# A change to a kernel

A Trainium2 kernel in Tile. Each change is traced through the code before it is run; then its result is given, and at the end why.

## The inputs

From the reference program:

~~~python
D_MODEL = 1024
BATCH = 1
SEQ = 256
DEPTH = 1
HEAD_DIM = 64
D_MIX = D_MODEL
MOBA_HEADS = (D_MIX // 2) // HEAD_DIM
NSA_HEADS = (D_MIX // 2) // HEAD_DIM
NSA_KV_GROUPS = 2
MOBA_BLOCK = 256
MOBA_TOPK = 3
MOBA_QCHUNK = 32
NSA_CMP_LEN = 32
NSA_CMP_STRIDE = 16
NSA_CMP_HIDDEN = 256
NSA_SLC_BLOCK = 64
NSA_SLC_TOPN = 16
NSA_WINDOW = 512
NSA_QCHUNK = 64
NSA_N_GATES = 3
REL_BUCKETS = 32
REL_MAX_EXACT = REL_BUCKETS // 2
REL_MAX_DIST = 128
N_BIAS_HEADS = MOBA_HEADS + NSA_HEADS
D_FF = 2816
RMS_EPS = 1e-6
PROJ_SIZES = (MOBA_HEADS * HEAD_DIM,) * 3 + (NSA_HEADS * HEAD_DIM,) + (NSA_KV_GROUPS * HEAD_DIM,) * 6 + (NSA_HEADS * NSA_N_GATES,)
D_IN_PROJ = sum(PROJ_SIZES)
PROJ_SPLITS = tuple(int(s) for s in np.cumsum(PROJ_SIZES)[:-1])
MIX_WIDTH = D_MODEL
PLE_DIM = 256
DA_WIDTH = MIX_WIDTH // 2
DA_HEADS = 4
DA_V_DIM = DA_WIDTH // DA_HEADS
DA_HEAD_DIM = DA_V_DIM // 2
ROT_DIM = DA_HEAD_DIM // 4
ROPE_THETA = 500000.0
Q_BLOCK = 128
HG_HEADS = 4
CHUNK = 64
def setup_inputs(seed=0):
    out = dict(first_inputs(seed))
    for name, value in second_inputs(seed + 1).items():
        if name != "x":
            out[name + "_2"] = value
    return out
def setup_inputs(seed=0):
    import zlib
    import numpy as np
    out = dict(_drawn_inputs(seed))
    spreads = {}
    factors = {'cmp_pos_k': 3.38,
     'lam_q1_2': 6.765,
     'lam_k1_2': 5.739,
     'lam_q2_2': 174.272,
     'hg_lb_gamma_2': 3.766,
     'hg_norm_g_2': 2.847,
     'ffn_conv_b_2': 6.377,
     'norm_ple_g_2': 21.254,
     'lam_k2_2': 64.0,
     'da_subln_g_2': 3.359,
     'norm_ffn_g_2': 2.862}
    for name, (base, spread) in spreads.items():
        noise = np.random.default_rng([zlib.crc32(name.encode()), seed]).standard_normal(out[name].shape)
        drawn = base * np.exp(spread * noise) if base else spread * noise
        out[name] = jnp.asarray(drawn.astype(out[name].dtype))
    for name, factor in factors.items():
        out[name] = (out[name] * factor).astype(out[name].dtype)
    return out
~~~

## The kernel

This version passes the check below. Parts that the changes do not touch are left out, as marked.

~~~python
import math
import numpy as np
import concourse.bacc as bacc
import concourse.bass as bass
import concourse.tile as tile
from concourse import mybir
from concourse.bass_utils import run_bass_kernel_spmd
F32 = mybir.dt.float32
F32R = mybir.dt.float32r
I32 = mybir.dt.int32
U8 = mybir.dt.uint8
AF = mybir.ActivationFunctionType
ALU = mybir.AluOpType
AX = mybir.AxisListType
PSUM = bass.MemoryType.PSUM
DRAM = bass.MemoryType.DRAM
P = 128
S = 256
D = 1024
KD = D // P
DFF = 2816
KF = DFF // P
NEG = -1e30
EPS = 1e-6
LATE = 3
NL, W_HD, W_HL, W_HX = 2, 3, 4, 2
W_C = 5, 2, 6, 5
W_M = 1, 2, 0
W_D = 1, 2, 1, 5, 4
ORDER2 = [("d", 0), ("v", 0), ("v", 1), ("d", 1), ("g", 0), ("g", 1)]
OUT2 = [0, 1, 4, 5, 6, 7, 2, 3]
SHARE = [5, 5, 5]
NG, NS, NT, NO = 4, 2, 1, 1
RM = 33
LEVELS = (1, 2, 4, 8, 16, 32, 64)
GAINS = ["norm_ffn1", "norm_mix", "norm_ffn2", "norm_final", "norm_mix_g_2", "norm_ffn_g_2", "norm_ple_g_2",
         "final_norm_g_2"]
C_GAIN = 0
C_CW = C_GAIN + 8 * len(GAINS)
C_CB = C_CW + 3 * KF
C_GAMMA = C_CB + KF
C_POS = C_GAMMA + 16
C_END = C_POS + 32
R_LAM = 0
R_SUB = 256
R_HGN = 384
R_FREQ = 512
R_END = 520
def _pieces(w):
    k, n = w.shape
    return np.ascontiguousarray(w.reshape(k // P, P, n // 256, 256).transpose(1, 2, 0, 3)).reshape(P, -1)
def _kt(w):
    k, n = w.shape
    return np.ascontiguousarray(w.reshape(k // P, P, n).transpose(1, 0, 2)).reshape(P, -1)
def _col(v):
    return np.asarray(v).reshape(-1, P).T
def _bucket(d):
    n = np.maximum(d, 0)
    nf = np.maximum(n, 1).astype(np.float32)
    large = 16 + (np.log(nf / np.float32(16)) / np.float32(math.log(8.0)) * np.float32(16)).astype(np.int32)
    return np.where(n < 16, n, np.minimum(large, 31))
def _onehot(d):
    r = np.where(d >= 0, _bucket(d), 32)
    return (np.arange(33)[:, None] == r[None, :]).astype(np.float32)
# ... lines 65 to 67 left out
    oh = _onehot(255 - i)
# ... lines 69 to 91 left out
    qb = w[:, 1536:2048].reshape(D, 2, 4, 64).transpose(0, 2, 1, 3).reshape(D, 512)
# ... lines 93 to 99 left out
    rb = g["rel_bias"]
# ... lines 101 to 114 left out
class Net:
    def __init__(self, tc, I, out, tap=None):
        self.tc, self.nc, self.I, self.out = tc, tc.nc, I, out
        self.tap = tap or (lambda name, ap: None)
        self.npiece = 0
        self.lanes = {}
        self.busy = False
        self.share = SHARE[0]
    def weave(self, lane, *gens):
        self.lanes.setdefault(lane, [1, []])[1].extend(gens)
    def tick(self):
        for lane in self.lanes.values():
            lane[0] -= 1
            if lane[0] <= 0 and lane[1]:
                self.advance(lane)
    def advance(self, lane):
        while lane[1]:
            w = next(lane[1][0], None)
            if w is not None:
                lane[0] = w
                return
            lane[1].pop(0)
    def finish(self, *names):
        for n in names:
            while self.lanes[n][1]:
                self.advance(self.lanes[n])
    def t2(self, name, dt=F32, cols=512):
        return self.p_t2.tile([P, cols], dt, tag="t2", name=name)
    def small(self, cols, name):
        return self.p_sm.tile([P, cols], F32, tag="small", name=name)
    def pg(self, name):
        return self.p_ps.tile([P, 512], F32, tag="g", name=name, bufs=NG)
    def pa(self, name, tag="s"):
        bufs = {"s": NS, "t": NT, "o": NO}[tag]
        return self.p_ps.tile([P, 512], F32, tag=tag, name=name, bufs=bufs)
    def piece(self, name, off, n=2048, parts=1):
        nc = self.nc
        raw = self.p_raw.tile([P, n], F32, tag="raw", name="raw")
        hi = self.p_hi.tile([P, n], F32R, tag="hi", name="hi")
        lo = self.p_lo.tile([P, n], F32R, tag="lo", name="lo")
        self.npiece += 1
        def load(a, b):
            nc.sync.dma_start(out=raw[:, a:b], in_=self.I[name][:, off + a:off + b])
        def split(a, b):
            nc.scalar.copy(hi[:, a:b], raw[:, a:b])
            cut = a + (b - a) * int(self.share) // 8 // 256 * 256
            if cut > a:
                nc.vector.tensor_sub(lo[:, a:cut], raw[:, a:cut], hi[:, a:cut].bitcast(F32))
            if cut < b:
                nc.gpsimd.tensor_sub(lo[:, cut:b], raw[:, cut:b], hi[:, cut:b].bitcast(F32))
        W = hi.rearrange("p (k c) -> p k c", c=256), lo.rearrange("p (k c) -> p k c", c=256)
# ... lines 166 to 171 left out
    def wide(self, name, j, parts=1):
        return self.piece(name, j * KD * 256, parts=parts)
    def mm3(self, ps, W, X, c0, k, kx, start, stop):
        wh, wl = W
        xh, xl = X
        mm = self.nc.tensor.matmul
        mm(ps, lhsT=wh[:, k, c0:c0 + P], rhs=xh[:, kx, :], start=start, stop=False)
        mm(ps, lhsT=wh[:, k, c0:c0 + P], rhs=xl[:, kx, :], start=False, stop=False)
        mm(ps, lhsT=wl[:, k, c0:c0 + P], rhs=xh[:, kx, :], start=False, stop=stop)
    def gemm_b(self, W, X, name, kt=KD, mid=None):
        ps = self.pg(name)
        for k in range(kt):
            if k == 5 and mid:
                next(mid)
            for m in range(2):
                self.mm3(ps[:, m * S:(m + 1) * S], W, X, m * P, k, k, k == 0 and m == 0, k == kt - 1 and m == 1)
            self.tick()
        return ps
    def gemm_a(self, W, X, name, kt=KD):
        ps = self.pg(name)
        mm = self.nc.tensor.matmul
        wh, wl = W
        xh, xl = X
        for k in range(kt):
            for tt in range(2):
                o = ps[:, tt * S:(tt + 1) * S]
                ts = slice(tt * P, (tt + 1) * P)
                mm(o, lhsT=xh[:, k, ts], rhs=wh[:, k, :], start=(k == 0 and tt == 0), stop=False)
                mm(o, lhsT=xh[:, k, ts], rhs=wl[:, k, :], start=False, stop=False)
                mm(o, lhsT=xl[:, k, ts], rhs=wh[:, k, :], start=False, stop=(k == kt - 1 and tt == 1))
            self.tick()
        return ps
    def next_in(self):
        xh = self.p_x.tile([P, KD, S], F32R, tag="xh", name="xh", bufs=1)
        xl = self.p_x.tile([P, KD, S], F32R, tag="xl", name="xl", bufs=1)
        return xh, xl
    def put_in(self, X, j, xj, gain):
        xh, xl = X
        g = self.gain(gain, j)
        self.nc.scalar.mul(xh[:, j, :], xj, g)
        self.nc.vector.scalar_tensor_tensor(xl[:, j, :], in0=xj, scalar=g, in1=xh[:, j, :].bitcast(F32),
                                            op0=ALU.mult, op1=ALU.subtract)
    def gain(self, name, j):
        c = C_GAIN + 8 * GAINS.index(name) + j
        return self.cols[:, c:c + 1]
    def sq_add(self, acc, xpair):
        nc = self.nc
        sq = self.t2("sq")
        nc.scalar.activation(sq, xpair, AF.Square)
        if acc is None:
            return sq
        r = self.t2("sqa")
        nc.vector.tensor_add(r, acc, sq)
        return r
# ... lines 226 to 238 left out
    def mean_col(self, acc, name):
        nc = self.nc
        pn = self.sum_col(acc)
        ms = self.small(2, name)
        nc.vector.tensor_scalar(ms, pn[:, 0:2], scalar1=1.0 / D, scalar2=EPS, op0=ALU.mult, op1=ALU.add)
        return ms
    def rsqrt(self, ms, n, name):
        r = self.small(n, name)
        self.nc.gpsimd.tensor_tensor(r, ms, self.mhalf[:, 0:n], op=ALU.pow)
        return r
    def bcast_ps(self, rc):
        nc = self.nc
        pb = self.pa("pb", "t")
        dg = self.p_w.tile([P, 2, P], F32, tag="dg", name="dg", bufs=1)
        nc.vector.tensor_mul(dg, self.ident[:, None, :].to_broadcast([P, 2, P]),
                             rc[:, :, None].to_broadcast([P, 2, P]))
        nc.tensor.matmul(pb[:, 0:S], lhsT=self.ones, rhs=dg.rearrange("p a b -> p (a b)"), start=True, stop=True)
        return pb
    def bcast(self, rc, name):
        nc = self.nc
        pb = self.bcast_ps(rc)
        rb = self.p_x.tile([P, 512], F32, tag="rb", name=name, bufs=2)
        nc.scalar.copy(rb.rearrange("p (a b) -> p a b", a=2), pb[:, None, 0:S].to_broadcast([P, 2, S]))
        return rb
    def norm(self, acc):
        rc = self.rsqrt(self.mean_col(acc(), "ms"), 2, "rc")
        yield
        yield rc, self.bcast(rc, "rb")
    def setup(self):
        nc, I = self.nc, self.I
        p = self.p_c
        self.x = self.p_x.tile([P, KD, S], F32, tag="x", name="x", bufs=1)
        self.cols = p.tile([P, C_END], F32, name="cols")
        nc.sync.dma_start(out=self.cols, in_=I["cols"])
        self.ones = p.tile([P, P], F32, name="ones")
        nc.vector.memset(self.ones, 1.0)
        self.mhalf = p.tile([P, 4], F32, name="mhalf")
        nc.vector.memset(self.mhalf, -0.5)
        warm = self.small(4, "warm")
        nc.scalar.activation(warm, self.mhalf, AF.Square)
    def setup_late(self):
        nc, I = self.nc, self.I
        p = self.p_c
        ld = nc.sync.dma_start
        cid = p.tile([P, 256], F32, name="cid")
        ld(out=cid, in_=I["c_ident"])
        self.ident, self.vmask = cid[:, 0:P], cid[:, P:256]
    def setup_rest(self):
        nc, I = self.nc, self.I
        p = self.p_c
        ld = nc.sync.dma_start
        self.rows = p.tile([P, R_END], F32, name="rows")
        ld(out=self.rows, in_=bass.AP(tensor=I["rows"].tensor, offset=I["rows"].offset, ap=[[0, P], [1, R_END]]))
        self.level = p.tile([P, len(LEVELS), 2, P], U8, name="level")
        self.w2 = p.tile([P, 2, 2, 64], F32, name="w2")
        ld(out=self.w2, in_=I["cmp_w2"].rearrange("p (e j c) -> p e j c", e=2, j=2))
        self.wg = p.tile([P, KD * 24], F32, name="wg")
        ld(out=self.wg, in_=I["w_in_g"])
    def setup_bias(self):
        nc, I = self.nc, self.I
        p = self.p_w
        rb = p.tile([33, 16], F32, tag="rbt", name="rbt", bufs=1)
        nc.vector.memset(rb[32:33, :], NEG)
        nc.sync.dma_start(out=rb[0:32, :], in_=I["rel_bias"])
        oh = [self.t2("oh") for _ in range(3)]
# ... lines 304 to 308 left out
        d1 = self.p_d.tile([16, 512], F32, name="d1")
        d3 = self.p_d.tile([8, 16 * RM], F32, name="d3")
        ps = self.pa("pbias")
# ... lines 312 to 322 left out
    def load_bias(self, pair):
        t = self.t2("toep")
        d = self.d1
        self.nc.sync.dma_start(out=t.rearrange("p (h c) -> p h c", h=2), in_=bass.AP(
            tensor=d.tensor, offset=d.offset + pair * 1024, ap=[[1, P], [512, 2], [1, S]]))
        return t
    def setup_rope(self):
        nc, I = self.nc, self.I
        p = self.p_c
        pi = p.tile([P, 2], I32, name="pi")
        nc.sync.dma_start(out=pi, in_=I["pos"])
        pf = p.tile([P, 2], F32, name="pf")
        nc.vector.tensor_copy(pf, pi)
        ang = p.tile([P, 16], F32, name="ang")
# ... lines 337 to 343 left out
        for shift in (0.25, 0.0):
            k = p.tile([P, 16], F32, name=f"kk{shift}")
            u = p.tile([P, 16], F32, name=f"uu{shift}")
            r = p.tile([P, 16], F32, name=f"rr{shift}")
# ... lines 348 to 356 left out
            s = p.tile([P, 2, 8], F32, name=f"cs{shift}")
            nc.scalar.activation(s.rearrange("p a b -> p (a b)"), r, AF.Sin)
            self.rope.append(s)
    def setup_small(self):
        nc = self.nc
        p = self.p_c
        pr = p.tile([P, 2, 64], F32, name="lampr")
        lam = self.rows[:, R_LAM:R_LAM + 256].rearrange("p (a b c) -> p a b c", a=2, b=2)
        nc.vector.tensor_mul(pr, lam[:, :, 0, :], lam[:, :, 1, :])
        sm = p.tile([P, 2], F32, name="lamsm")
        nc.vector.tensor_reduce(sm, pr, axis=AX.X, op=ALU.add)
        ex = p.tile([P, 2], F32, name="lamex")
        nc.scalar.activation(ex, sm, AF.Exp)
        nl = p.tile([P, 1], F32, name="nlam")
        nc.vector.tensor_sub(nl, ex[:, 1:2], ex[:, 0:1])
        self.nlam = p.tile([P, 1], F32, name="nlam2")
        nc.vector.tensor_scalar_sub(self.nlam, nl, 0.2)
        gm = self.cols[:, C_GAMMA:C_GAMMA + 16].rearrange("p (d e h) -> p d e h", d=2, e=2)
        m = p.tile([P, 2, 4], F32, name="gmax")
        nc.vector.tensor_max(m, gm[:, :, 0, :], gm[:, :, 1, :])
        e = p.tile([P, 2, 2, 4], F32, name="gexp")
# ... lines 378 to 380 left out
        s = p.tile([P, 2, 4], F32, name="gsum")
        nc.vector.tensor_add(s, e[:, 0], e[:, 1])
        nc.vector.reciprocal(s, s)
        self.lb = p.tile([P, 2, 4], F32, name="lb")
        nc.vector.tensor_mul(self.lb, e[:, 0], s)
        self.oml = p.tile([P, 2, 4], F32, name="oml")
# ... lines 387 to 392 left out
        self.subg = p.tile([P, P], F32, name="subg")
        nc.vector.tensor_scalar_mul(self.subg, self.rows[:, R_SUB:R_SUB + P], 1.0 - (0.8 - 0.6))
    def ffn(self, X, stat, wg, wu, wd, alpha, done, conv=False, first=None, aside=None):
        nc = self.nc
        self.share = SHARE[0]
        rb = None
        hh, hl = [], []
        late = 5
        def finish(c, pg, pu):
            t = self.t2("ft")
            nc.vector.tensor_mul(t, pg, rb)
# ... lines 404 to 417 left out
        for c in range(KF // 2):
            parts = 2 if first and c < 3 else 1
            G, U = first if first and c == 0 else (self.wide(wg, c, parts), self.wide(wu, c, parts))
            pg, pu = self.pg("pgate"), self.pg("pup")
            for k in range(KD):
                if c * KD + k == late:
                    next(stat)
                if c * KD + k == late + LATE:
                    rb = next(stat)[1]
                    for w in wait:
                        finish(*w)
                for W, ps in ((G, pg), (U, pu)):
                    for m in range(2):
                        self.mm3(ps[:, m * S:(m + 1) * S], W, X, m * P, k, k, k == 0 and m == 0,
                                 k == KD - 1 and m == 1)
            if rb is None:
                wait.append((c, pg, pu))
            else:
                finish(c, pg, pu)
            if c in (aside or {}):
                aside[c]()
        for mp in range(4):
            ps = self.pg("pdown")
            k = 0
            for n in (8, 8, 6):
                W = self.piece(wd, (mp * KF + k) * 256, n * 256)
# ... lines 444 to 449 left out
    def conv(self, a, c):
        nc = self.nc
        o = self.t2("fc")
        for m in range(2):
            j = 2 * c + m
            w = lambda i: self.cols[:, C_CW + 3 * j + i:C_CW + 3 * j + i + 1]
            am, om = a[:, m * S:(m + 1) * S], o[:, m * S:(m + 1) * S]
            nc.scalar.activation(om, am, AF.Identity, bias=self.cols[:, C_CB + j:C_CB + j + 1], scale=w(1))
            nc.vector.scalar_tensor_tensor(om[:, 1:S], in0=am[:, 0:S - 1], scalar=w(0), in1=om[:, 1:S],
                                           op0=ALU.mult, op1=ALU.add)
            nc.vector.scalar_tensor_tensor(om[:, 0:S - 1], in0=am[:, 1:S], scalar=w(2), in1=om[:, 0:S - 1],
                                           op0=ALU.mult, op1=ALU.add)
        return o
    def residual(self, gain):
        nc = self.nc
        def done(mp, ps, alpha):
            if mp == 0:
                done.X, done.acc = self.next_in(), None
            xp = self.x[:, 2 * mp:2 * mp + 2, :]
            xf = xp.rearrange("p a b -> p (a b)")
            if alpha == 1.0:
                nc.vector.tensor_add(xf, ps, xf)
            else:
                nc.vector.scalar_tensor_tensor(xf, in0=ps, scalar=alpha, in1=xf, op0=ALU.mult, op1=ALU.add)
            for j in range(2):
                self.put_in(done.X, 2 * mp + j, xp[:, j, :], gain)
            done.acc = self.sq_add(done.acc, xf)
        return done
    def out_proj(self, name, O, order, done, need=None):
        for r in range(2):
            js = (2 * r, 2 * r + 1)
            pcs = [self.wide(name, j) for j in js]
            pss = [self.pg("pout") for _ in js]
            head, tail = (order[:6], order[6:]) if r == 0 else ([], order)
            def step(k, W, ps, start, stop):
                if need:
                    need(k)
                for m in range(2):
                    self.mm3(ps[:, m * S:(m + 1) * S], W, O[k // 2], m * P, k, k % 2, start and m == 0, stop and m == 1)
                self.tick()
            for n, k in enumerate(head):
                for W, ps in zip(pcs, pss):
                    step(k, W, ps, n == 0, False)
            for j, W, ps in zip(js, pcs, pss):
                for n, k in enumerate(tail):
                    step(k, W, ps, not head and n == 0, n == len(tail) - 1)
                done(j, ps, 1.0)
    def split(self, dst, src):
        self.nc.scalar.copy(dst[0], src)
        self.nc.vector.tensor_sub(dst[1], src, dst[0].bitcast(F32))
    def split_q(self, dst, i, po):
        v = [d[:, i, :].rearrange("p (a b) -> p a b", a=2) for d in dst]
        self.split(v, self.view(po, P - 1, [P, 2], [-1, P]))
    def attn_map(self, q, k, bias, gate, pv):
        nc = self.nc
        s = self.pa("s_ps")
        nc.tensor.matmul(s[:, 0:P], lhsT=q[:, 0:P], rhs=k[:, 0:P], start=True, stop=True)
        nc.tensor.matmul(s[:, P:384], lhsT=q[:, P:S], rhs=k[:, 0:S], start=True, stop=True)
        lg = self.p_w.tile([P, 384], F32, tag="lg", name="lg", bufs=2)
        e = self.p_w.tile([P, 384], F32, tag="ee", name="ee", bufs=3)
        nm = self.small(2, "nm")
        den = self.small(2, "den")
        rng = (slice(0, P), slice(P, 384))
        for i, (sl, bs) in enumerate(zip(rng, (bias[:, P:S], bias[:, 0:S]))):
            nc.vector.tensor_tensor_reduce(lg[:, sl], s[:, sl], bs, op0=ALU.add, op1=ALU.min, scale=-1.0,
                                           scalar=1e20, accum_out=nm[:, i:i + 1])
            nc.scalar.activation(e[:, sl], lg[:, sl], AF.Exp, bias=nm[:, i:i + 1], scale=-1.0,
                                 accum_out=den[:, i:i + 1])
        nc.vector.reciprocal(den, den)
        for i, sl in enumerate(rng):
            if gate is None:
                nc.vector.tensor_scalar_mul(e[:, sl], e[:, sl], den[:, i:i + 1])
            else:
                nc.vector.tensor_scalar(e[:, sl], e[:, sl], scalar1=den[:, i:i + 1], scalar2=gate(i), op0=ALU.mult,
                                        op1=ALU.mult)
        yield
        pt = self.pa("pt_ps", "t")
        for i in range(3):
            nc.tensor.transpose(pt[:, i * P:(i + 1) * P], e[:, i * P:(i + 1) * P], self.ident)
        r = self.p_w.tile([P, 384], F32, tag="pt", name="pt", bufs=3)
        nc.vector.tensor_copy(r, pt[:, 0:384])
        yield
        pv(r)
    def pipeline(self, chains, waits):
        prev = None
        for c in chains:
            if isinstance(c, int):
                yield c
                continue
            next(c)
            yield waits[0]
            if prev:
                yield from self.rest(prev, waits)
            prev = c
        yield from self.rest(prev, waits)
    @staticmethod
    def rest(c, waits):
        next(c)
        yield waits[1]
        next(c, None)
        if waits[2]:
            yield waits[2]
    def pv(self, po, v0, v1, pt, start, stop):
        nc = self.nc
        nc.tensor.matmul(po[:, 0:S], lhsT=v0, rhs=pt[:, 0:S], start=start, stop=False)
        nc.tensor.matmul(po[:, P:S], lhsT=v1, rhs=pt[:, S:384], start=False, stop=stop)
    def evac_b(self, ps, rb, name):
        t = self.t2(name)
        self.nc.vector.tensor_mul(t, ps, rb)
        return t.rearrange("p (a b) -> p a b", a=2)
    def evac_q(self, ps, rb, name):
        t = self.t2(name)
        self.nc.vector.scalar_tensor_tensor(
            self.view(t, P - 1, [P, 4], [-1, P]), in0=ps.rearrange("p (a b) -> p a b", a=4), scalar=0.125,
            in1=rb.rearrange("p (a b) -> p a b", a=4), op0=ALU.mult, op1=ALU.mult)
        return t.rearrange("p (a b) -> p a b", a=2)
    def evac_a(self, ps, rc, name):
        t = self.t2(name)
        for tt in range(2):
            self.nc.scalar.mul(t[:, tt * S:(tt + 1) * S], ps[:, tt * S:(tt + 1) * S], rc[:, tt:tt + 1])
        return t.rearrange("p (a b) -> p a b", a=2)
    def blocks(self, ps, e, rb, pos):
        nc = self.nc
        c2 = self.t2("c2")
        c3 = c2.rearrange("p (g t) -> p g t", g=2)
        src = ps[:, e * S:(e + 1) * S]
        for g in range(2):
            r = slice(g * 64, g * 64 + 64)
            nc.vector.tensor_mul(c3[0:64, g, :], src[r, :], rb[r, 0:S])
            nc.vector.tensor_mul(c3[64:P, g, 0:S - 1], src[r, 1:S], rb[r, 1:S])
        bt = self.t2("cb")
        nc.gpsimd.memset(bt, 0.0)
        b4 = bt.rearrange("p (i g n) -> p i g n", i=16, g=2)
        nc.vector.tensor_add(b4[:, :, :, 0:15], self.view(c2, 0, [2, 16], [S, 2], [16, 15]),
                             self.view(self.cols, pos, [1, 16], [0, 2], [0, 15]))
        bh = [self.t2("cbh", F32R).rearrange("p (i c) -> p i c", c=64) for _ in range(2)]
        for h in range(2):
            src = bt[:, h * 256:(h + 1) * 256].rearrange("p (i c) -> p i c", c=32)
            nc.scalar.copy(bh[h][:, :, 0:32], src)
            nc.vector.tensor_sub(bh[h][:, :, 32:64], src, bh[h][:, :, 0:32].bitcast(F32))
        return bh
    def compress(self, bh, w1, use):
        nc = self.nc
        ph = self.pa("ph")
        for h in range(2):
            wh, wl = self.piece(w1, h * 2048)
            for i in range(8):
                n = h * 8 + i
                one = lambda st, sp: nc.tensor.matmul(ph[0:64, 0:S], lhsT=bh[h][:, i, :], rhs=wh[:, i, :], start=st,
                                                      stop=sp)
                two = lambda: nc.tensor.matmul(ph[0:32, 0:S], lhsT=bh[h][:, i, 0:32], rhs=wl[:, i, :], start=False,
                                               stop=False)
                if n < 15:
                    one(n == 0, False)
                    two()
                else:
                    two()
                    one(False, True)
                if i % 3 == 2:
                    self.tick()
        def chain():
            t = self.t2("ch")
            nc.scalar.copy(t[0:32, 0:S], ph[32:64, 0:S])
            nc.vector.tensor_add(t[0:32, 0:S], ph[0:32, 0:S], t[0:32, 0:S])
            nc.scalar.activation(t[0:32, 0:S], t[0:32, 0:S], AF.Silu)
            yield W_C[0]
            pt = self.pa("pct", "t")
            for j in range(2):
                nc.tensor.transpose(pt[:, j * 32:(j + 1) * 32], t[0:32, j * P:(j + 1) * P], self.ident[0:32, 0:32])
            yield from use(pt)
        self.weave("c", chain())
    def mixer1(self, X, stat, done):
        nc = self.nc
        self.share = SHARE[1]
        pc = self.gemm_b(self.wide("w_in", 0), X, "pkc")
        pk = self.gemm_b(self.wide("w_in", 1), X, "pks", mid=stat)
        rc, rb = next(stat)
        bk = self.blocks(pc, 0, rb, C_POS)
        bv = self.blocks(pc, 1, rb, C_POS + 16)
        kT = self.evac_b(pk, rb, "ksw")
        pv = self.gemm_a(self.wide("w_in", 2), X, "pvs")
        V = self.evac_a(pv, rc, "vsw")
        gh = self.p_w.tile([P, KD, 24], F32R, tag="gh", name="gh", bufs=1)
        gl = self.p_w.tile([P, KD, 24], F32R, tag="gl", name="gl", bufs=1)
        g3 = self.wg.rearrange("p (k c) -> p k c", c=24)
        nc.scalar.copy(gh, g3)
        nc.vector.tensor_sub(gl, g3, gh.bitcast(F32))
        pgt = self.pa("pgt")
        for k in range(KD):
            for n, (w, x) in enumerate(((gh, X[0]), (gh, X[1]), (gl, X[0]))):
                nc.tensor.matmul(pgt[0:24, 0:S], lhsT=w[:, k, :], rhs=x[:, k, :], start=k == 0 and n == 0,
                                 stop=k == KD - 1 and n == 2)
# ... lines 642 to 645 left out
        gates = self.p_w.tile([P, 2, 24], F32, tag="gates", name="gates", bufs=1)
        def gate_chain():
            yield W_C[0]
            pt = self.pa("pgtt", "t")
            for tt in range(2):
                nc.tensor.transpose(pt[:, tt * 24:tt * 24 + 24], gt[0:24, tt * P:(tt + 1) * P], self.ident[0:24, 0:24])
            nc.vector.tensor_copy(gates, pt[:, 0:48].rearrange("p (a b) -> p a b", a=2))
        self.weave("c", gate_chain())
        qb = []
        for j in range(2):
            t = self.evac_q(self.gemm_b(self.wide("w_in", 3 + j), X, "pqb"), rb, "qb")
            qb += [t[:, 0, :], t[:, 1, :]]
        kbd = self.small(32, "kbd")
        vbd = self.p_w.tile([P, 2, 64], F32, tag="vbd", name="vbd", bufs=1)
        pcT = []
        def keys(hk):
            h1 = self.t2("h1k")[:, 0:64].rearrange("p (j c) -> p j c", j=2)
            nc.vector.tensor_copy(h1, hk[:, 0:64].rearrange("p (j c) -> p j c", j=2))
            yield W_C[1]
            pk = self.pa("pkcmp", "t")
            for j in range(2):
                nc.tensor.matmul(pk[0:64, 0:32], lhsT=self.w2[:, 0, j, :], rhs=h1[:, j, :], start=j == 0, stop=j == 1)
            nc.vector.memset(kbd, 0.0)
            nc.vector.tensor_copy(kbd[0:64, 0:16], pk[0:64, 0:16])
            nc.vector.tensor_copy(kbd[64:P, 16:32], pk[0:64, 16:32])
        def values(hv):
            h4 = self.t2("h1v").rearrange("p (j r c) -> p j r c", j=2, r=8)[:, :, 0:4, :]
            nc.vector.tensor_copy(h4, hv[:, 0:64].rearrange("p (j c) -> p j c", j=2)[:, :, None, :].to_broadcast(
                [P, 2, 4, 32]))
            yield W_C[1]
            pvc = self.pa("pvcmp", "t")
            for j in range(2):
                nc.tensor.matmul(pvc[:, 0:64], lhsT=h4[:, j].rearrange("p r c -> p (r c)"), rhs=self.w2[:, 1, j, :],
                                 start=j == 0, stop=j == 1)
            nc.vector.tensor_mul(vbd, pvc[:, None, 0:64].to_broadcast([P, 2, 64]),
                                 self.vmask.rearrange("p (a b) -> p a b", a=2))
            pcT.append(vbd)
        self.compress(bk, "cmp_w1_k", keys)
        self.weave("c", self.cmp_weights(qb, kbd, gates, pcT))
        self.compress(bv, "cmp_w1_v", values)
        O = [(self.t2("oh", F32R).rearrange("p (a b) -> p a b", a=2), self.t2("ol", F32R).rearrange(
            "p (a b) -> p a b", a=2)) for _ in range(4)]
        moba, ready, bias = [None] * 2, [0] * 4, []
        def close(o, i, po):
            self.split_q(O[o], i, po)
            ready[o] += 1
        def maps():
            bias.append(self.load_bias(4))
            for r in range(4):
                bias.append(self.load_bias(5 + r if r < 3 else 0))
                B, po = bias.pop(0), []
                for g in range(2):
                    for br in range(2):
                        def pv(m, r=r, g=g, br=br, po=po):
                            if not po:
                                po.append(self.pa("po", "o"))
                                nc.tensor.matmul(po[0][:, 0:S], lhsT=vbd[32 * r:32 * r + 32].rearrange("p a b -> p (a b)"),
                                                 rhs=pcT[0][32 * r:32 * r + 32, :], start=True, stop=False)
                            vc = slice(br * P + g * 64, br * P + g * 64 + 64)
                            self.pv(po[0][g * 64:g * 64 + 64, :], V[:, 0, vc], V[:, 1, vc], m, False, br == 1)
                            if g == 1 and br == 1:
                                close(2 + r // 2, r % 2, po[0])
                        rows = slice(g * 64, g * 64 + 64)
                        c = (g * 4 + r) * 3 + 1 + br
                        yield self.attn_map(qb[r][rows, :], kT[rows, br, :], B[:, g * S:(g + 1) * S],
                                            lambda i, c=c: gates[:, i, c:c + 1], pv)
                        while len(pcT) < 2:
                            yield 1
            for j in range(2):
                while moba[j] is None:
                    yield 1
                qa, ka, va = moba[j]
                for i in range(2):
                    if 2 * j + i < 3:
                        bias.append(self.load_bias(2 * j + i + 1))
                    B, po = bias.pop(0), []
                    for h in range(2):
                        def pv(m, i=i, h=h, j=j, po=po, va=va):
                            if not po:
                                po.append(self.pa("po", "o"))
                            vc = slice(i * P + h * 64, i * P + h * 64 + 64)
                            self.pv(po[0][h * 64:h * 64 + 64, :], va[:, 0, vc], va[:, 1, vc], m, True, True)
                            if h == 1:
                                close(j, i, po[0])
                        rows = slice(h * 64, h * 64 + 64)
                        yield self.attn_map(qa[rows, i, :], ka[rows, i, :], B[:, h * S:(h + 1) * S], None, pv)
        self.weave("m", self.pipeline(maps(), W_M))
        for j in range(2):
            qa = self.evac_q(self.gemm_b(self.wide("w_in", 5 + j), X, "pqa"), rb, "qa")
            ka = self.evac_b(self.gemm_b(self.wide("w_in", 7 + j), X, "pka"), rb, "ka")
            va = self.evac_a(self.gemm_a(self.wide("w_in", 9 + j), X, "pva"), rc, "va")
            moba[j] = qa, ka, va
        def need(k):
            while ready[k // 2] < 2:
                self.tick()
        self.out_proj("w_out", O, [4, 5, 6, 7, 0, 1, 2, 3], done, need)
    def cmp_weights(self, qb, kbd, gates, out):
        nc = self.nc
        bias = self.p_w.tile([P, 2, P], F32, tag="cbias", name="cbias", bufs=1)
        d = self.d3
        for tt in range(2):
            for a in range(8):
                nc.sync.dma_start(
                    out=bias[a * 16:(a + 1) * 16, tt, :].rearrange("p (h n) -> p h n", n=16),
                    in_=bass.AP(tensor=d.tensor, offset=d.offset + 10 - 8 * tt + a,
                                ap=[[RM, 16], [16 * RM, 8], [1, 16]]))
        yield W_C[3]
        s = self.pa("sc_ps")
        for tt in range(2):
            for r in range(4):
                nc.tensor.matmul(s[:, tt * P + r * 32:tt * P + r * 32 + 32], lhsT=qb[r][:, tt * P:(tt + 1) * P],
                                 rhs=kbd, start=True, stop=True)
        lg = self.t2("clg")[:, 0:S]
        l3 = lg.rearrange("p (h n) -> p h n", n=16)
        nc.vector.tensor_add(lg, s[:, 0:S], bias.rearrange("p a b -> p (a b)"))
        m = self.small(16, "cm")
        nc.vector.tensor_reduce(m, l3, axis=AX.X, op=ALU.max)
        nc.vector.tensor_scalar_max(m, m, -1e29)
        nc.vector.tensor_sub(l3, l3, m[:, :, None].to_broadcast([P, 16, 16]))
        nc.scalar.activation(lg, lg, AF.Exp)
        den = self.small(16, "cden")
        nc.vector.tensor_reduce(den, l3, axis=AX.X, op=ALU.add)
        nc.vector.tensor_scalar_max(den, den, 1e-30)
        nc.vector.reciprocal(den, den)
        gv = gates.rearrange("p t (g r b) -> p t r g b", g=2, r=4)
        d4 = den.rearrange("p (t r g) -> p t r g", t=2, r=4)
        for tt in range(2):
            nc.vector.tensor_mul(d4[:, tt], d4[:, tt], gv[:, tt, :, :, 0])
        nc.vector.tensor_mul(l3, l3, den[:, :, None].to_broadcast([P, 16, 16]))
        yield W_C[2]
        pt = self.pa("pcw", "t")
        for tt in range(2):
            nc.tensor.transpose(pt[:, tt * P:(tt + 1) * P], lg[:, tt * P:(tt + 1) * P], self.ident)
        r = self.p_w.tile([P, S], F32, tag="pcT", name="pcT", bufs=1)
        nc.vector.tensor_copy(r, pt[:, 0:S])
        out.append(r)
    def hgrn(self, ps_q, ps_f, ps_b, j, rb):
        nc = self.nc
        q = self.evac_b(ps_q, rb, "hq")
        sig = {}
        for d, ps in enumerate((ps_f, ps_b)):
            z = self.t2("hz")
            nc.vector.tensor_mul(z, ps, rb)
            for sg in (1, -1):
                t = self.t2("hs")
                nc.scalar.activation(t, z, AF.Sigmoid, scale=float(sg))
                sig[d, sg] = t.rearrange("p (a b) -> p a b", a=2)
        out = [None] * 2
        heads = [self.hgrn_head(q, sig, j, i, out) for i in range(2)]
        return out, heads
    def hgrn_head(self, q, sig, j, i, out):
        nc = self.nc
        if True:
            h = 2 * j + i
            F, K, Q = self.t2("hf"), self.t2("hk"), self.t2("hqq")
            for d in range(2):
                sl = slice(d * S, (d + 1) * S)
                nc.vector.tensor_scalar(F[:, sl], sig[d, 1][:, i, :], scalar1=self.oml[:, d, h:h + 1],
                                        scalar2=self.lb[:, d, h:h + 1], op0=ALU.mult, op1=ALU.add)
                nc.scalar.mul(K[:, sl], sig[d, -1][:, i, :], self.oml[:, d, h:h + 1])
            kd = self.t2("hkd")[:, 0:S]
            nc.gpsimd.tensor_add(kd, K[:, 0:S], K[:, S:512])
# ... lines 808 to 810 left out
            A = self.t2("hA")
# ... lines 812 to 820 left out
            T = F
            for li, L in enumerate(LEVELS):
# ... lines 823 to 826 left out
                kc = self.p_w.tile([P, S], F32, tag="kc", name="kc", bufs=4)
# ... lines 828 to 837 left out
                if L < 64:
                    T2 = self.p_w.tile([P, S], F32, tag="hT", name="hT", bufs=2 * NL)
                    nc.vector.tensor_mul(T2[:, 0:n].rearrange("p (d a) -> p d a", d=2),
                                         self.view(T, 0, [n, 2], [2, nb]), self.view(T, 1, [n, 2], [2, nb]))
                    T = T2
# ... lines 843 to 850 left out
    def view(t, off, *dims):
        a = t[:, :]
        return bass.AP(tensor=a.tensor, offset=a.offset + off, ap=[list(a.ap[0])] + [list(d) for d in dims])
    def rope_in(self, t):
        nc = self.nc
        v = t.rearrange("p t (m d) -> p t m d", d=64)
        x1, x2 = v[:, :, :, 0:8], v[:, :, :, 8:16]
        cos, sin = (self.rope[i][:, :, None, :].to_broadcast([P, 2, 4, 8]) for i in range(2))
        a, b, c, d = (self.p_w.tile([P, 2, 4, 8], F32, tag=f"rp{i}", name=f"rp{i}", bufs=2) for i in range(4))
        nc.vector.tensor_mul(a, x1, cos)
        nc.vector.tensor_mul(b, x2, sin)
        nc.vector.tensor_mul(c, x2, cos)
        nc.vector.tensor_mul(d, x1, sin)
        nc.vector.tensor_sub(x1, a, b)
        nc.vector.tensor_add(x2, c, d)
    def heads_t(self, t, scale, name):
        nc = self.nc
        pt = self.pa("ht_ps", "t")
        for i in range(2):
            for tt in range(2):
                nc.tensor.transpose(pt[:, i * S + tt * P:i * S + tt * P + P], t[:, tt, i * P:(i + 1) * P], self.ident)
        r = self.t2(name)
        if scale == 1.0:
            nc.scalar.copy(r, pt)
        else:
            nc.scalar.mul(r, pt, scale)
        return r.rearrange("p (a b) -> p a b", a=2)
    def head_norm(self, po, scale, name):
        nc = self.nc
        sq = self.t2("hnsq")
# ... lines 881 to 891 left out
    def to_out(self, o, dst):
        nc = self.nc
        pt = self.pa("ot_ps", "t")
        for i in range(2):
            for tt in range(2):
                c = tt * S + i * P
                nc.tensor.transpose(pt[:, i * S + tt * P:i * S + tt * P + P], o[:, c:c + P], self.ident)
        self.split(dst, pt.rearrange("p (a b) -> p a b", a=2))
    def mixer2(self, X, stat, done):
# ... lines 901 to 903 left out
        O = [None] * 4
        def to_out(i, o):
            O[i] = tuple(self.t2(n, F32R).rearrange("p (a b) -> p a b", a=2) for n in ("oh", "ol"))
            self.to_out(o, O[i])
        A = []
# ... lines 909 to 921 left out
        def diff(j):
            q = self.evac_a(self.gemm_a(piece(j), X, "pda"), rc, "da")
            self.rope_in(q)
            k = self.evac_a(self.gemm_a(piece(2 + j), X, "pda"), rc, "da")
            self.rope_in(k)
            q = self.heads_t(q, 0.125, "daT")
            dv = self.evac_a(self.gemm_a(piece(4 + j), X, "pdv"), rc, "dv")
            k = self.heads_t(k, 1.0, "daT")
            self.weave("d", self.diff_pair(q, k, dv, sub, lambda o: to_out(j, o)))
        def values(j):
            hv = self.evac_a(self.gemm_a(piece(12 + j), X, "phv"), rc, "hv")
            self.weave("v", self.hgrn_out(A[j], hv, hgo, j))
        def gate(j):
            pg = self.gemm_a(piece(14 + j), X, "phg")
            sg = self.t2("hg")
# ... lines 937 to 940 left out
            nc.gpsimd.tensor_mul(s4, s4, gn)
            def chain():
                while hgo[j] is None:
                    yield 1
                nc.vector.tensor_mul(sg, sg, hgo[j])
                yield W_D[4]
                to_out(2 + j, sg)
# ... lines 948 to 950 left out
        def need(k):
            while O[k // 2] is None:
                self.tick()
# ... lines 954 to 993 left out
    def diff_head(self, q, k, v, po):
# ... lines 995 to 1013 left out
        wt = self.p_w.tile([P, S], F32, tag="kc", name="dwt", bufs=4)
# ... lines 1015 to 1018 left out
    def build(self, stop=None):
        nc, tc = self.nc, self.tc
        from contextlib import ExitStack
        with ExitStack() as es:
            pool = lambda name, bufs, **kw: es.enter_context(tc.tile_pool(name=name, bufs=bufs, **kw))
# ... lines 1024 to 1034 left out
            X = self.next_in()
            G, U = (self.piece(n, 0, parts=0) for n in ("w_ffn1_gate", "w_ffn1_up"))
# ... lines 1037 to 1049 left out
            def late():
                self.setup_small()
                self.setup_rope()
# ... lines 1053 to 1103 left out
    def load_p(self):
        nc = self.nc
        pt = self.p_raw.tile([P, 512], F32, tag="raw", name="pT")
        nc.sync.dma_start(out=pt, in_=self.I["pT"])
        ph, pl = (self.p_w.tile([P, 512], F32R, tag=n, name=n, bufs=1) for n in ("ph", "pl"))
        nc.scalar.copy(ph, pt)
        nc.vector.tensor_sub(pl, pt, ph.bitcast(F32))
        self.Pm = (ph.rearrange("p (k t) -> p k t", k=2), pl.rearrange("p (k t) -> p k t", k=2))
    def ple(self, X, stat):
# ... lines 1113 to 1116 left out
        for j in range(4):
            W = (wh[:, 2 * j:2 * j + 2, :], wl[:, 2 * j:2 * j + 2, :])
# ... lines 1119 to 1122 left out
        acc, rb, xg = None, None, []
        for j in range(4):
            W = self.wide("w_ple_gate_2", j)
# ... lines 1126 to 1154 left out
        rb = self.p_x.tile([P, 512], F32, tag="rb", name="rbf", bufs=2)
# ... lines 1156 to 1165 left out
def kernel(**inputs):
    nc = bacc.Bacc("TRN2", target_bir_lowering=False, num_devices=1)
    a = _layout(inputs)
    aps = {k: nc.dram_tensor(f"in_{k}", v.shape, mybir.dt.from_np(v.dtype), kind="ExternalInput").ap()
           for k, v in a.items()}
    out = nc.dram_tensor("out", (P, KD * S), F32, kind="ExternalOutput").ap()
    with tile.TileContext(nc) as tc:
        Net(tc, aps, out).build()
    r = run_bass_kernel_spmd(nc, [{f"in_{k}": v for k, v in a.items()}], core_ids=[0])
    o = r.results[0]["out"].reshape(P, KD, S).transpose(2, 1, 0).reshape(1, S, D)
    return np.ascontiguousarray(o)
~~~

## The check

Each version is built for the chip and then run in the instruction-level simulator with its race detector on. The run must end, and the outputs must be finite and agree with the reference within bounds. A version can fail by a data race, a semaphore race, a deadlock, NaN or inf, wrong values, a read of memory that it has not written, or a refusal by the build. The simulator fills memory that was never written with NaN and refuses most reads of bytes that still belong to an earlier tile. Tile gives a tile its slot at its first write; tiles of one tag take their slots in the order in which the code first writes them, while other ready work may be reordered; a deadlock over slots is found when the kernel is built.

## Change 1, to the kernel above

~~~diff
--- before.py
+++ after.py
@@ -500,18 +500,44 @@
     def split_q(self, dst, i, po):
         v = [d[:, i, :].rearrange("p (a b) -> p a b", a=2) for d in dst]
         self.split(v, self.view(po, P - 1, [P, 2], [-1, P]))
-    def attn_map(self, q, k, bias, gate, pv):
+    def logits(self, q, k):
         nc = self.nc
         s = self.pa("s_ps")
         nc.tensor.matmul(s[:, 0:P], lhsT=q[:, 0:P], rhs=k[:, 0:P], start=True, stop=True)
         nc.tensor.matmul(s[:, P:384], lhsT=q[:, P:S], rhs=k[:, 0:S], start=True, stop=True)
+        return s[:, 0:P], s[:, P:384]
+    def logits2(self, q, K):
+        nc = self.nc
+        s0, s1 = self.pa("s0_ps"), self.pg("s1_ps")
+        for n, k in enumerate(K):
+            nc.tensor.matmul(s0[:, 0:S], lhsT=q[:, 0:P], rhs=k.rearrange("p (b t) -> p b t", b=2)[:, :, 0:P],
+                             start=n == 0, stop=n == 1)
+        for n, k in enumerate(K):
+            nc.tensor.matmul(s1, lhsT=q[:, P:S], rhs=k, start=n == 0, stop=n == 1)
+        return [(s0[:, b * P:(b + 1) * P], s1[:, b * S:(b + 1) * S]) for b in range(2)]
+    def split_rows(self, t, g, lo, name):
+        nc = self.nc
+        own, other = slice(g * 64, g * 64 + 64), slice(64 - g * 64, 128 - g * 64)
+        hi = self.t2(name, F32R)
+        nc.scalar.copy(hi[own, :], t[own, :])
+        if not lo:
+            nc.vector.tensor_sub(hi[other, :], t[own, :], hi[own, :].bitcast(F32))
+            return hi
+        nc.scalar.copy(hi[other, :], t[own, :])
+        lo = self.t2(name, F32R)
+        for rows in (own, other):
+            nc.vector.tensor_sub(lo[rows, :], t[own, :], hi[own, :].bitcast(F32))
+        return hi, lo
+    def attn_map(self, s, bias, gate, pv):
+        nc = self.nc
+        s = s()
         lg = self.p_w.tile([P, 384], F32, tag="lg", name="lg", bufs=2)
         e = self.p_w.tile([P, 384], F32, tag="ee", name="ee", bufs=3)
         nm = self.small(2, "nm")
         den = self.small(2, "den")
         rng = (slice(0, P), slice(P, 384))
         for i, (sl, bs) in enumerate(zip(rng, (bias[:, P:S], bias[:, 0:S]))):
-            nc.vector.tensor_tensor_reduce(lg[:, sl], s[:, sl], bs, op0=ALU.add, op1=ALU.min, scale=-1.0,
+            nc.vector.tensor_tensor_reduce(lg[:, sl], s[i], bs, op0=ALU.add, op1=ALU.min, scale=-1.0,
                                            scalar=1e20, accum_out=nm[:, i:i + 1])
             nc.scalar.activation(e[:, sl], lg[:, sl], AF.Exp, bias=nm[:, i:i + 1], scale=-1.0,
                                  accum_out=den[:, i:i + 1])
@@ -626,7 +652,8 @@
         rc, rb = next(stat)
         bk = self.blocks(pc, 0, rb, C_POS)
         bv = self.blocks(pc, 1, rb, C_POS + 16)
-        kT = self.evac_b(pk, rb, "ksw")
+        kT = self.evac_b(pk, rb, "ksw").rearrange("p a b -> p (a b)")
+        K2 = [self.split_rows(kT, g, True, "ks2") for g in range(2)]
         pv = self.gemm_a(self.wide("w_in", 2), X, "pvs")
         V = self.evac_a(pv, rc, "vsw")
         gh = self.p_w.tile([P, KD, 24], F32R, tag="gh", name="gh", bufs=1)
@@ -651,10 +678,13 @@
                 nc.tensor.transpose(pt[:, tt * 24:tt * 24 + 24], gt[0:24, tt * P:(tt + 1) * P], self.ident[0:24, 0:24])
             nc.vector.tensor_copy(gates, pt[:, 0:48].rearrange("p (a b) -> p a b", a=2))
         self.weave("c", gate_chain())
-        qb = []
+        qb, q2 = [], [[], []]
         for j in range(2):
             t = self.evac_q(self.gemm_b(self.wide("w_in", 3 + j), X, "pqb"), rb, "qb")
             qb += [t[:, 0, :], t[:, 1, :]]
+            for g in range(2):
+                h = self.split_rows(t.rearrange("p a b -> p (a b)"), g, False, "qb2")
+                q2[g] += [h[:, 0:S], h[:, S:512]]
         kbd = self.small(32, "kbd")
         vbd = self.p_w.tile([P, 2, 64], F32, tag="vbd", name="vbd", bufs=1)
         pcT = []
@@ -683,10 +713,11 @@
         self.compress(bk, "cmp_w1_k", keys)
         self.weave("c", self.cmp_weights(qb, kbd, gates, pcT))
         self.compress(bv, "cmp_w1_v", values)
-        O = [(self.t2("oh", F32R).rearrange("p (a b) -> p a b", a=2), self.t2("ol", F32R).rearrange(
-            "p (a b) -> p a b", a=2)) for _ in range(4)]
+        O = [None] * 4
         moba, ready, bias = [None] * 2, [0] * 4, []
         def close(o, i, po):
+            if O[o] is None:
+                O[o] = tuple(self.t2(n, F32R).rearrange("p (a b) -> p a b", a=2) for n in ("oh", "ol"))
             self.split_q(O[o], i, po)
             ready[o] += 1
         def maps():
@@ -695,7 +726,11 @@
                 bias.append(self.load_bias(5 + r if r < 3 else 0))
                 B, po = bias.pop(0), []
                 for g in range(2):
+                    s2 = []
                     for br in range(2):
+                        def logits(r=r, g=g, br=br, s2=s2):
+                            s2.extend([] if s2 else self.logits2(q2[g][r], K2[g]))
+                            return s2[br]
                         def pv(m, r=r, g=g, br=br, po=po):
                             if not po:
                                 po.append(self.pa("po", "o"))
@@ -705,9 +740,8 @@
                             self.pv(po[0][g * 64:g * 64 + 64, :], V[:, 0, vc], V[:, 1, vc], m, False, br == 1)
                             if g == 1 and br == 1:
                                 close(2 + r // 2, r % 2, po[0])
-                        rows = slice(g * 64, g * 64 + 64)
                         c = (g * 4 + r) * 3 + 1 + br
-                        yield self.attn_map(qb[r][rows, :], kT[rows, br, :], B[:, g * S:(g + 1) * S],
+                        yield self.attn_map(logits, B[:, g * S:(g + 1) * S],
                                             lambda i, c=c: gates[:, i, c:c + 1], pv)
                         while len(pcT) < 2:
                             yield 1
@@ -728,7 +762,8 @@
                             if h == 1:
                                 close(j, i, po[0])
                         rows = slice(h * 64, h * 64 + 64)
-                        yield self.attn_map(qa[rows, i, :], ka[rows, i, :], B[:, h * S:(h + 1) * S], None, pv)
+                        yield self.attn_map(lambda: self.logits(qa[rows, i, :], ka[rows, i, :]), B[:, h * S:(h + 1) * S],
+                                            None, pv)
         self.weave("m", self.pipeline(maps(), W_M))
         for j in range(2):
             qa = self.evac_q(self.gemm_b(self.wide("w_in", 5 + j), X, "pqa"), rb, "qa")
~~~

### Trace

**Step 1. Hunks in order.**
- `attn_map` loses its two score matmuls. `logits` has them on one "s" bank; `logits2` fills `s0_ps` (tag "s", NS=2) and `s1_ps` (tag "g", NG=4); `split_rows` makes F32R t2 tiles; `attn_map` calls `s()` and reads `s[i]`.
- `K2`: per group a hi and a lo tile, 4 t2 tiles in all.
- `q2`: per j and g one t2 tile, 4 in all.
- `O` starts as `[None] * 4`, filled inside `close`.
- `maps`: `s2` is shared by br=0 and br=1 of one (r, g).
- The last loop passes a lambda around `self.logits`.

**Step 2. Split arithmetic and operands.** For g=0, own is 0:64 and other is 64:128; for g=1 they swap (64:128 and 0:64). The q tile holds hi in own and `t - hi` in other. K hi holds hi in both halves, K lo holds the remainder in both. Contracting over 128 rows, `q·Khi` gives qh·kh + ql·kh, and `q·Klo` gives qh·kl + ql·kl. That is the full product. Both SBUF inputs of every `tensor_sub` start at own, so they share a quadrant. All 128 rows are written before a matmul reads them. Matmul operands are F32R on both sides.

**Step 3. PSUM shapes and flags.** `s0[:, 0:S]` takes rhs [128, 2, 128], 256 columns: branch 0 keys 0..127, then branch 1 keys 0..127. `s1` takes 512 columns, exactly one 2 KiB bank. Each bank has one group: start at n=0, stop at n=1, with no second start in between. Branch b reads `s0[:, b*128:...]` and `s1[:, b*256:...]`, widths 128 and 256, matching `lg[:, 0:128]` and `lg[:, 128:384]`. Values are right.

**Step 4. Late binding.** Does `lambda: self.logits(qa[rows, i, :], ...)` see a later `i`? `pipeline` runs `next(c)` directly after receiving c, while `maps` is suspended at that yield. `s = s()` is executed in that first `next`, so the variables are still current.

**Step 5. `O`.** `out_proj` calls `need(k)` before reading `O[k // 2]`, and `need` ticks until `ready[k // 2]` is 2. Both halves are written by `split_q` before that, and `out_proj` holds the same list. No `None` reaches a matmul.

**Step 6. How long do the shared banks live?** `s0_ps` and `s1_ps` are allocated in the br=0 chain, and br=1 reads them as its `s2[1]`. After yielding the br=0 map, `maps` goes into `while len(pcT) < 2: yield 1`. Only when two entries exist does it yield br=1. So the first pair of banks waits for both `cmp_weights` and `values`.

Lane "c" receives, in order: `gate_chain`, the keys `chain()`, `cmp_weights`, then, after the second `compress`, the values `chain()`. `gate_chain` finishes within the 16 ticks of the two "pqb" gemms. The second `compress` ticks at i=2 and i=5 for each h, 4 ticks. Its first tick starts the keys chain, which reads the keys `ph` and waits 5. Then comes `weave("m", ...)`. Counting ticks of the following gemms (8 each; lane "c" goes before "m"; hidden lines of `piece` are not counted on):
- tick 1: "m" starts; br=0 of (0,0) writes `s0_ps`, `s1_ps`.
- tick 2: "pct" transposes, then wait 2.
- tick 4: keys done; `cmp_weights` starts its DMAs and waits 5.
- tick 9: `sc_ps` is written through `self.pa("sc_ps")`, tag "s"; `clg`, `cm`, `cden` follow; wait 6.
- tick 15: `pcT` gets r; the values chain reads its `ph`, wait 5.
- tick 20: "pct"; wait 2. Tick 22: `vbd` is appended, and br=1 is traced.

**Step 7. Tag "g".** First writes: pqa, s1_ps, pka (before tick 9), pva (before tick 17). That is four tiles in four slots, and pqa is evacuated after tick 8. The next g tile follows tick 24, after the br=1 reads are traced. No shortage by itself.

**Step 8. Tag "s".** First writes in code order: keys `ph`, values `ph`, `s0_ps`, `sc_ps`. Keys `ph` is released by the keys chain, so `s0_ps` can take its slot. Then both slots are held: values `ph` and `s0_ps`. `sc_ps` needs one. Before the change, `s_ps` was consumed entirely inside the br=0 step, so its slot came free; now it does not.

**Step 9. Can reordering free the values `ph`?** Its reader is `nc.scalar.copy(t[0:32, 0:S], ph[32:64, 0:S])`, with `t = self.t2("ch")`. That copy is otherwise ready. It is, however, the first write of a "t2" tile, and `lg = self.t2("clg")` is first written earlier in the code, by `nc.vector.tensor_add(lg, s[:, 0:S], ...)`. Tiles of a tag are first written in code order, so `ch` waits for `clg`, `clg` waits for `sc_ps`, and `sc_ps` waits for `ph`. That closes a cycle.

**Step 10. Can reordering free `s0_ps`?** Its last reader is the br=1 `tensor_tensor_reduce`, which also first-writes `nm` through `accum_out`, tag "small". Earlier in that tag stand `cm` and `cden`, first written from `clg` data. So `nm` waits for `cm`, `cm` for `sc_ps`, and `sc_ps` for `s0_ps`. Besides, `maps` places br=1's earlier "t2" and "small" neighbours after the same point. The second way out is blocked too.

**Step 11. Sensitivity to the count.** From the start of the keys chain, `sc_ps` comes at least 5+2+5 = 12 ticks later, while only 3 more ticks remain in the second `compress` before "m" is woven. "m" therefore starts first with a wide margin. Values `ph` is always read after `sc_ps`, since the lane is sequential.

**Step 12. Remaining place.** The t2 pool gains eight longer-lived tiles. The pool's `bufs` is in the left-out part of `build`, so no total is formed.

**Step 13. Weighing.** Arithmetic, flags, binding and the `O` handling hold. The shared `s0_ps` held across the `pcT` wait leaves no "s" slot for `sc_ps`, and both releases hang on tiles ordered behind `sc_ps`'s consumers. The forecast is a slot deadlock found at build time, ahead of any simulated value.

Verdict before the run: it deadlocks (chance of passing: 6 in 100).

### Result

The version deadlocked.

~~~text
DeadlockException: Deadlock detected!
Tile sc_ps_2919 (needed by I-2920, InstMatmult from kernel.py::791) is waiting for a slot of tag 's' of pool 'ps' (bufs=2); all of that tag's slots are held by ph_2747, s0_ps_2816.
Tile s1_ps_3099 (needed by I-3102, InstMatmult from kernel.py::516) is waiting for a slot of tag 'g' of pool 'ps' (bufs=4); all of that tag's slots are held by pka_2912, pqa_3087, pva_3002, s1_ps_2817.
Tile hi_3928 (needed by I-3931, InstTensorCopy from kernel.py::159) is waiting for a slot of tag 'hi' (without tag= or offset=, a tile's tag is its name) of pool 'hi' (bufs=4); all of that tag's slots are held by hi_3212, hi_3333, hi_3446, hi_3453.
Tile raw_4064 (needed by I-4067, InstDMACopy from kernel.py::157) is waiting for a slot of tag 'raw' (without tag= or offset=, a tile's tag is its name) of pool 'raw' (bufs=3); all of that tag's slots are held by raw_3927, raw_3934, raw_4057.
If the tiles on a line above must be live at the same time, raise bufs= for their tag or give some of them another tag.
  line 1207, in kernel: with tile.TileContext(nc) as tc:
~~~

## Trying a fix

Steps 6 and 8 to 10 found it: `sc_ps_2919` lacks an "s" slot because `ph_2747` and `s0_ps_2816` hold both. The `pcT` wait must precede `logits2`, so the shared banks never span it; sharing then stays intact. The other printed wait, for `moba`, spans no shared bank.

~~~diff
--- before.py
+++ after.py
@@ -727,4 +727,6 @@
                 B, po = bias.pop(0), []
                 for g in range(2):
+                    while len(pcT) < 2:
+                        yield 1
                     s2 = []
                     for br in range(2):
@@ -744,6 +746,4 @@
                         yield self.attn_map(logits, B[:, g * S:(g + 1) * S],
                                             lambda i, c=c: gates[:, i, c:c + 1], pv)
-                        while len(pcT) < 2:
-                            yield 1
             for j in range(2):
                 while moba[j] is None:
~~~

When `logits2` first runs, both `ph` readers and the `sc_ps` readers are already traced, so no "s" or "small" tile of lane "c" stands behind `s0_ps`. Each `s1_ps` is read one map later, which four "g" slots allow. The open risk is tag "t2": near r=3 about 19 tiles may be live (four `K2`, two `q2`, `V`, six of `moba`, two biases, four of `O`), and its `bufs` is not printed. A pass is more likely than not. Chance of passing: 77 in 100.

The patched version passed the check.

The run confirms that waiting for `pcT` before the shared scores ends the cycle, and that the suspected "t2" shortage does not stop the build; the patched version was not run on a chip. It cures the fault for the check and keeps the sharing, giving up the first map's overlap with the compressed-branch chains. "must precede" is too strong: by the printed code, tracing the values chain's `ph` copy before `sc_ps` would be another way out.

## Why change 1 failed

The deciding rule is the check's: tiles of one tag are first written in code order, so ready work cannot release a slot if it first-writes a tile that its tag queues behind a tile filled from the waiting one. Before the change, both reads of a score bank were traced in the `next(c)` that wrote it, so no suspension of `maps` lay between. The other lines of the message are likely pile-up.

On a chip. The build stops while the instructions are being ordered, so no program exists and nothing reaches a chip.

The trace in hindsight. Steps 8 to 10 decided it, on the tick count of step 6; both holders they named are in the message.

Step 10 has one false remark: "`maps` places br=1's earlier "t2" and "small" neighbours after the same point". The "t2" tile that br=1 reads as bias is `B`, from `load_bias(4)`, traced at tick 1, before `sc_ps`. The block is `nm` behind `cm`.

The message gives holders and waiters, not the edges of steps 9 and 10; those come from the code. The wait for a second `s1_ps` does not contradict step 7, which found no shortage of "g" by itself. The place that step 12 left open sufficed in the patched version, and no second fault showed.

To carry over. When a change makes one tile serve two pipeline steps, list what is traced between its first write and its last read. Count the slots of its tag there, and check whether each holder's reader first-writes a tile that its own tag queues behind a tile filled from the waiting one.
